# Two-layer gated convolution, recurrent attention and pooling network over token blocks

A Trainium2 kernel in Tile, and a series of changes to it. Each change is traced through the code, then its result is given.

The kernel walks blocks of up to 384 tokens through phases A to E, passing intermediates between phases through DRAM tiles such as `cvD`, `ybD`, `gluD` and `gateD`. `split_w` and `split_h` cut each operand into a high and a low F32R part, and `gemm_A` and `gemm_B` accumulate three TensorE passes over eight K tiles. Weights, activations and staging data rotate through the tags `w`, `h` and `st` with 12, 12 and 2 slots, and `trt` alternates two PSUM tags of one slot each. Once `PIN["on"]` is set, `tc.keep_in_program_order` holds every `mmul` and `mtr` on TensorE behind the last TensorE instruction traced before it, be it an unpinned matmul of `ada_sum`. In phase C a full block has six units; `PrepC` prepares the next block beside them, and from the second block on `background` advances `per_unit` steps after a unit, which is 1 here because the prompt gives more than eight blocks.

## The inputs

The reference program's inputs, by name, type and shape:

~~~text
x_prompt: float32 [1, 4096, 1024]
x_sample: float32 [1, 32, 1024]
c_prompt: float32 [1, 1024]
c_sample: float32 [1, 1024]
state_conv: float32 [1, 1, 30, 512]
state_gla: float32 [1, 1, 4, 64, 128]
state_pool: float32 [1, 1, 15, 1024]
norm_g: float32 [2, 1024]
ada_w: float32 [2, 1024, 3072]
ada_b: float32 [2, 3072]
ev_w_in: float32 [1, 1024, 3088]
ev_conv_w: float32 [1, 31, 512]
ev_conv_b: float32 [1, 512]
ev_ln_g: float32 [1, 512]
ev_ln_b: float32 [1, 512]
ev_gate_w2: float32 [1, 16, 256]
ev_gate_b: float32 [1, 256]
ev_head_g: float32 [1, 512]
ev_w_out: float32 [1, 1024, 1024]
od_w_in: float32 [1, 1024, 2048]
od_group_w: float32 [1, 4, 256, 256]
od_group_b: float32 [1, 1024]
od_scale: float32 [1, 1024]
od_w_out: float32 [1, 1024, 1024]
final_g: float32 [1024]
~~~

## The kernel

This version passes the check below. Parts that the changes do not touch are left out, as marked.

~~~python
from contextlib import ExitStack
import concourse.bass as bass
import concourse.tile as tile
from concourse import mybir
from concourse.masks import make_identity
from concourse._compat import with_exitstack
F32 = mybir.dt.float32
F32R = mybir.dt.float32r
BF16 = mybir.dt.bfloat16
U8 = mybir.dt.uint8
AF = mybir.ActivationFunctionType
ALU = mybir.AluOpType
PSUM = bass.MemoryType.PSUM
P = 128
D = 1024
KT = D // P
TB = 384
EPS = 1e-6
CW = 31
CP = CW - 1
PP = 15
WINS = (2, 4, 8, 16)
TAU = 1.0 / 16.0
SLOT = 2112
# ... lines 25 to 33 left out
):
    nc = tc.nc
    L = x_prompt.shape[1]
    NS = x_sample.shape[1]
# ... lines 38 to 60 left out
    NB = len(blocks)
    LB = blocks[-1]
    assert LB.np % P == 0 and LB.np > 0 and L % P == 0
    def rows(ap_p, ap_s, blk, c0, n, seq):
        if seq:
            return ap_s[0, 0:n, :]
        return ap_p[0, blk.start + c0:blk.start + c0 + n, :]
    cst = ctx.enter_context(tc.tile_pool(name="cst", bufs=1))
    wp = ctx.enter_context(tc.tile_pool(name="wp", bufs=12))
    hp = ctx.enter_context(tc.tile_pool(name="hp", bufs=12))
    stg = ctx.enter_context(tc.tile_pool(name="stg", bufs=2))
    sm = ctx.enter_context(tc.tile_pool(name="sm", bufs=3))
    pp = ctx.enter_context(tc.tile_pool(name="pp", bufs=1, space=PSUM))
    turn = {"m": 0, "t": 0}
    def mm(shape, name):
        t = pp.tile(shape, F32, tag=f"m{turn['m']}", name=name, bufs=2)
        turn["m"] = (turn["m"] + 1) % 3
        return t
    def trt(shape, name):
        t = pp.tile(shape, F32, tag=f"t{turn['t']}", name=name, bufs=1)
        turn["t"] = (turn["t"] + 1) % 2
        return t
    def dr(shape, name):
        return tc.dram_tile(shape, F32, name=name)
# ... lines 85 to 93 left out
    def split_w(w, st, nk, n):
        nc.scalar.activation(w[:, 0], st, AF.Copy)
        nc.vector.tensor_tensor(out=w[:, 1], in0=st, in1=w[:, 0].bitcast(F32), op=ALU.subtract)
    def wslot(name):
        return wp.tile([P, SLOT], F32R, tag="w", name=name)
    def load_wB(src, name, pool=None):
        st = stg.tile([P, KT, P], F32, tag="st", name=f"st_{name}")
        nc.sync.dma_start(st, src)
        t = wslot(f"w_{name}") if pool is None else pool.tile([P, 2 * KT * P], F32R, tag="wx", name=f"w_{name}", bufs=4)
        w = t[:, 0:2 * KT * P].rearrange("p (s k n) -> p s k n", s=2, k=KT)
        split_w(w, st, KT, P)
        return w
    def load_wA(src, name, n):
        st = stg.tile([P, 2, n], F32, tag="st", name=f"st_{name}")
        nc.sync.dma_start(st, src)
        t = wslot(f"w_{name}")
        w = t[:, 0:4 * n].rearrange("p (s k n) -> p s k n", s=2, k=2)
        split_w(w, st, 2, n)
        return w
    def split_h(src, n, name, hi_act, xpool=None):
        if xpool is None:
            h = hp.tile([P, 2, TB], F32R, tag="h", name=name)
        else:
            h = xpool[0].tile([P, 2, TB], F32R, tag="hx", name=name, bufs=xpool[1])
        if hi_act:
            nc.scalar.activation(h[:, 0, :n], src, AF.Copy)
        else:
            nc.vector.tensor_copy(h[:, 0, :n], src)
        nc.vector.tensor_tensor(out=h[:, 1, :n], in0=src, in1=h[:, 0, :n].bitcast(F32), op=ALU.subtract)
        return h
    PASS = ((0, 0), (0, 1), (1, 0))
    PIN = {"on": False}
    def mmul(*args, **kw):
        ins = nc.tensor.matmul(*args, **kw)
        if PIN["on"]:
            tc.keep_in_program_order(ins)
    def mtr(*args):
        ins = nc.tensor.transpose(*args)
        if PIN["on"]:
            tc.keep_in_program_order(ins)
    EARLY = (0, 1, 2, 3, 4, 5, 6, 7)
    LATE = (6, 7, 0, 1, 2, 3, 4, 5)
    def gemm_B(ps, w, h, n, ks=EARLY):
        m = 0
        for k in ks:
            for (wi, hi) in PASS:
                mmul(ps[:, :n], w[:, wi, k, :], h[k][:, hi, :n], start=(m == 0), stop=(m == 3 * KT - 1))
                m += 1
    def gemm_A(ps, h, c0, n, wf, cols, ks=EARLY):
        m = 0
        for k in ks:
            for (hi, wi) in PASS:
                mmul(ps[:n, :cols], h[k][:, hi, c0:c0 + n], wf(k, wi), start=(m == 0), stop=(m == 3 * KT - 1))
                m += 1
    def rstd_pool(out, ss, n, m, inv, name):
        t = sm.tile([P, m], F32, tag=f"rt{m}", name=f"rt_{name}")
        nc.gpsimd.tensor_scalar(out=t[:n], in0=ss, scalar1=inv, scalar2=EPS, op0=ALU.mult, op1=ALU.add)
        nc.gpsimd.tensor_tensor(out=out, in0=t[:n], in1=mhalf[:n, 0:m], op=ALU.pow)
    ident = cst.tile([P, P], F32, name="ident")
    make_identity(nc, ident)
    mhalf = cst.tile([P, 16], F32, name="mhalf")
    nc.gpsimd.memset(mhalf, -0.5)
    trif = hp.tile([P, P], F32, tag="h", name="trif")
# ... lines 157 to 159 left out
    tri = cst.tile([P, 2, P], U8, name="tri")
    for j in range(2):
        nc.vector.tensor_copy(tri[:, j, :], trif)
    scm = cst.tile([P, TB], F32, name="scm")
# ... lines 164 to 166 left out
    ones = cst.tile([P, 1], F32, name="ones")
    nc.gpsimd.memset(ones, 1.0)
    cinv = cst.tile([P, 16], F32, name="cinv")
    for t in range(16):
        nc.gpsimd.memset(cinv[:, t:t + 1], 1.0 / (t + 1))
    NR = 114
    R_C, R_AB, R_NG, R_CB, R_LG, R_LB, R_HG, R_GRB, R_SC, R_GB = 0, 16, 64, 80, 84, 88, 92, 96, 104, 112
    cv = cst.tile([P, P], F32, name="cv")
    cs = cst.tile([P, KT, 2], F32, name="cs")
    mod = [cst.tile([P, 2, 24], F32, name=f"mod{l}") for l in range(2)]
    gsc = [cst.tile([P, 2, 8], F32, name=f"gsc{l}") for l in range(2)]
    gbs = cst.tile([P, 8], F32, name="gbs")
    cwt = cst.tile([P, 4, CW], F32, name="cwt")
    stc = cst.tile([P, 4, CP], F32, name="stc")
    ust = cst.tile([P, 8, PP], F32, name="ust")
    gw2 = cst.tile([16, 256], F32, name="gw2")
    nc.sync.dma_start(gw2, ev_gate_w2[0])
    rs1 = cst.tile([P, gt], F32, name="rs1")
    def ada_cols(l, c0, ps, nm):
        m0 = c0 // P
        nc.vector.tensor_tensor(
            out=mod[l][:, :, m0:m0 + nm].rearrange("p s m -> p m s"), in0=ps,
            in1=cv[:, R_AB + 24 * l + m0:R_AB + 24 * l + m0 + nm].unsqueeze(2).to_broadcast([P, nm, 2]),
            op=ALU.add)
    def ada_pe(l, c0, aw, pool):
        ps = trt([2, 256], f"ps_ar{l}_{c0}")
        for k in range(KT):
            nc.tensor.matmul(ps, cs[:, k, :], aw[:, k, :], start=(k == 0), stop=(k == KT - 1))
        r = pool.tile([2, 256], F32, tag="ar", name=f"ar{l}_{c0}", bufs=1)
        nc.scalar.activation(r, ps, AF.Copy)
        ps = trt([P, 2, 2], f"ps_ac{l}_{c0}")
        for m in range(2):
            nc.tensor.transpose(ps[:, m, :], r[:, m * P:(m + 1) * P], ident[:2, :2])
        ada_cols(l, c0, ps, 2)
    def ada_acc(acc, first, w, k):
        for s in range(2):
            if first:
                nc.vector.tensor_scalar(out=acc[:, s, :], in0=w, scalar1=cs[:, k, s:s + 1], scalar2=None, op0=ALU.mult)
            else:
                nc.vector.scalar_tensor_tensor(out=acc[:, s, :], in0=w, scalar=cs[:, k, s:s + 1], in1=acc[:, s, :],
                                               op0=ALU.mult, op1=ALU.add)
    def ada_sum(l, c0, acc, n, pool):
        if c0 < 2048:
            ps = trt([P, n // P, 2], f"ps_as{l}_{c0}")
            for m in range(n // P):
                for s in range(2):
                    nc.tensor.matmul(ps[:, m, s:s + 1], acc[:, s, m * P:(m + 1) * P], ones[:, 0:1], start=True, stop=True)
            ada_cols(l, c0, ps, n // P)
        else:
            for s in range(2):
                br = pool.tile([1, n], F32, tag="br", name=f"br{l}_{c0}{s}", bufs=1)
                nc.sync.dma_start(br, ada_b[l, c0:c0 + n].unsqueeze(0))
                ps = trt([1, n], f"ps_ag{l}_{c0}{s}")
                nc.tensor.matmul(ps, ones[:, 0:1], acc[:, s, :], start=True, stop=True)
                nc.vector.tensor_tensor(out=br, in0=ps, in1=br, op=ALU.add)
                nc.sync.dma_start(gateD[l][s:s + 1, c0 - 2048:c0 - 2048 + n], br)
    def ada_dve(l, c0, aw, pool):
        acc = pool.tile([P, 2, 256], F32, tag="acc", name=f"acc{l}_{c0}", bufs=1)
        for k in range(KT):
            ada_acc(acc, k == 0, aw[:, k, :], k)
        ada_sum(l, c0, acc, 256, pool)
    def ada_back(l, c0, pool):
        acc = pool.tile([P, 2, 512], F32, tag="acc", name=f"acc{l}_{c0}", bufs=1)
        for kp in range(4):
            st = stg.tile([P, 2, 512], F32, tag="st", name=f"aw{l}_{c0}{kp}")
            nc.sync.dma_start(st, ada_w[l].rearrange("(k p) n -> p k n", p=P)[:, 2 * kp:2 * kp + 2, c0:c0 + 512])
            for q in range(2):
                ada_acc(acc, kp == 0 and q == 0, st[:, q, :], 2 * kp + q)
        yield
        yield
        yield
        ada_sum(l, c0, acc, 512, pool)
        yield
    def ada_scale(l):
        nc.vector.scalar_tensor_tensor(
            out=gsc[l], in0=mod[l][:, :, 8:16], scalar=1.0,
            in1=cv[:, R_NG + 8 * l:R_NG + 8 * l + 8].unsqueeze(1).to_broadcast([P, 2, 8]),
            op0=ALU.add, op1=ALU.mult)
    def prepB(blk, xpool=None):
        hs = []
        for kp in range(4):
            hf = stg.tile([P, 2, TB], F32, tag="st", name=f"hfB{blk.i}_{kp}")
            nc.sync.dma_start(hf[:, :, :blk.n], hfD[blk.i][:, 2 * kp:2 * kp + 2, :])
            for q in range(2):
                hs.append(split_h(hf[:, q, :blk.n], blk.n, f"hB{blk.i}_{kp}{q}", True,
                                  (xpool, 2) if kp == 3 and xpool is not None else None))
        return hs
    odin = od_w_in[0].rearrange("(k p) n -> p k n", p=P)
    spT = cst.tile([P, 8, 16], F32, name="spT")
    folds = {}
    def fold_load(g):
        wv = wp.tile([P, KT, 256], F32, tag="w", name=f"wvf{g}")
        nc.sync.dma_start(wv, odin[:, :, g * 256:(g + 1) * 256])
        gw = hp.tile([P, 2, 256], F32, tag="h", name=f"gw{g}")
        nc.sync.dma_start(gw, od_group_w[0, g].rearrange("(k p) n -> p k n", p=P))
        folds[g] = wv, gw
    def fold(g):
        wv, gw = folds[g]
        wT = wp.tile([P, 2, D], F32, tag="w", name=f"wvT{g}")
        for ck in range(2):
            for q in range(2):
# ... lines 268 to 270 left out
                nc.scalar.activation(wT[:, ck, q * 512:(q + 1) * 512], ps, AF.Copy)
                yield
        wo = wp.tile([P, KT, 256], F32, tag="w", name=f"wvo{g}")
        for kp in range(4):
# ... lines 275 to 279 left out
            nc.scalar.activation(wo[:, 2 * kp:2 * kp + 2, :], ps, AF.Copy)
            yield
        nc.sync.dma_start(wvD[g], wo)
        ps = mm([P, 2, 16], f"ps_us{g}")
# ... lines 284 to 287 left out
        for m in range(2):
            j = 2 * g + m
            nc.vector.tensor_scalar(out=ust[:, j, :], in0=ps[:, m, 0:PP], scalar1=cv[:, R_SC + j:R_SC + j + 1],
                                    scalar2=None, op0=ALU.mult)
        yield
    win = ev_w_in[0].rearrange("(k p) n -> p k n", p=P)
    def load_x(blk, src, pool):
        xs = []
        for i, (c0, n, seq) in enumerate(blk.subs):
            xt = pool.tile([P, D], F32, tag="x", name=f"x_{blk.i}_{i}", bufs=3)
            nc.sync.dma_start(xt[:n], src(blk, i, c0, n, seq))
            xs.append(xt)
        return xs
    def modT(blk, xs, l, k, pool, tag, lname):
        ps = trt([P, TB], f"pst_{lname}{blk.i}_{k}")
        for (c0, n, seq), xt in zip(blk.subs, xs):
            nc.tensor.transpose(ps[:, c0:c0 + n], xt[:n, k * P:(k + 1) * P], ident[:n, :n])
        hf = pool.tile([P, TB], F32, tag=tag, name=f"hf_{lname}{blk.i}_{k}")
        for (c0, n, seq) in blk.segs:
            nc.scalar.activation(hf[:, c0:c0 + n], ps[:, c0:c0 + n], AF.Identity,
                                 scale=gsc[l][:, seq, k:k + 1], bias=mod[l][:, seq, k:k + 1])
        return hf
    def conv(items):
        for (out, src, c, w) in items:
            nc.vector.tensor_scalar(out=out[:, :w], in0=src[:, 0:w], scalar1=cwt[:, c, 0:1],
                                    scalar2=cv[:, R_CB + c:R_CB + c + 1], op0=ALU.mult, op1=ALU.add)
        for j in range(1, CW):
            for (out, src, c, w) in items:
                nc.vector.scalar_tensor_tensor(out=out[:, :w], in0=src[:, j:j + w], scalar=cwt[:, c, j:j + 1],
                                               in1=out[:, :w], op0=ALU.mult, op1=ALU.add)
    def conv_store(blk, co, c):
        nc.sync.dma_start(cvD[blk.i][c][:, 0:blk.np], co[:, 0:blk.np])
        if blk.last:
            nc.sync.dma_start(cvD[blk.i][c][:, blk.np:blk.n], co[:, blk.np + CP:blk.n + CP])
    GW = TB + CP
    with tc.tile_pool(name="A", bufs=2, reuse_waits="tile") as ap_:
        vc = hp.tile([P, P], F32, tag="h", name="vc")
        nc.sync.dma_start(vc[0:8, :], c_prompt[0].rearrange("(r p) -> r p", p=P))
        nc.sync.dma_start(vc[8:16, :], c_sample[0].rearrange("(r p) -> r p", p=P))
        vr = hp.tile([P, P], F32, tag="h", name="vr")
# ... lines 328 to 338 left out
        for i, c0 in enumerate((0, 1024, 256, 1280, 512, 1536, 768, 1792)):
            aw = wp.tile([P, KT, 256], F32, tag="w", name=f"aw0_{c0}")
# ... lines 341 to 344 left out
        spr = stg.tile([PP, D], F32, tag="st", name="spr")
# ... lines 346 to 349 left out
        nc.vector.tensor_tensor(out=gbs, in0=cv[:, R_GRB:R_GRB + 8], in1=cv[:, R_SC:R_SC + 8], op=ALU.mult)
        xsrc0 = lambda blk, i, c0, n, seq: rows(x_prompt, x_sample, blk, c0, n, seq)
        def prep0_load(blk):
            xs = load_x(blk, xsrc0, ap_)
            for i, ((c0, n, seq), xt) in enumerate(zip(blk.subs, xs)):
                junk = ap_.tile([P, D], BF16, tag="junk", name=f"junk{blk.i}_{i}", bufs=1)
                ss = sm.tile([P, 1], F32, tag="ss", name=f"ss{blk.i}_{i}")
                nc.scalar.activation(junk[:n], xt[:n], AF.Square, accum_out=ss[:n])
                r = sm.tile([P, 1], F32, tag="r", name=f"r{blk.i}_{i}")
                rstd_pool(r[:n], ss[:n], n, 1, 1.0 / D, f"{blk.i}_{i}")
                nc.scalar.activation(xt[:n], xt[:n], AF.Copy, scale=r[:n])
            return xs
        def prep0(blk, xs, k):
            hf = modT(blk, xs, 0, k, ap_, "hf", "a")
            nc.sync.dma_start(hfD[blk.i][:, k, :], hf[:, :blk.n])
            return split_h(hf[:, :blk.n], blk.n, f"h0_{blk.i}_{k}", True, (ap_, 3) if k >= 6 else None)
        xs = prep0_load(blocks[0])
        for c0 in range(0, 1024, 256):
            ada_pe(0, 1024 + c0, adw[1024 + c0], ap_)
            ada_dve(0, c0, adw[c0], ap_)
        ada_scale(0)
        ps = trt([P, 8, 16], "ps_sp")
# ... lines 372 to 374 left out
        cw_r = hp.tile([CW, 512], F32, tag="h", name="cw_r")
        nc.sync.dma_start(cw_r, ev_conv_w[0])
        sc_r = hp.tile([CP, 512], F32, tag="h", name="sc_r")
# ... lines 378 to 395 left out
        def load_B(idx):
            e = bord[idx]
            if e[0] == "wv":
                kp = e[1]
                wBn[e[0], kp] = load_wv(kp)
            else:
                wBn[e[0], e[1]] = load_wB(win[:, :, e[2]:e[2] + P], f"{e[0]}{e[1]}")
        def load_wv(kp):
            st = stg.tile([P, 2, 528], F32, tag="st", name=f"st_wv{kp}")
            nc.sync.dma_start(st[:, :, 0:512], win[:, 2 * kp:2 * kp + 2, 2048:2560])
            nc.sync.dma_start(st[:, :, 512:528], win[:, 2 * kp:2 * kp + 2, 3072:3088])
            t = wslot(f"w_wv{kp}")
            w = t.rearrange("p (s k n) -> p s k n", s=2, k=2)
            split_w(w, st, 2, 528)
            return w
        back = [lambda c0=c0: list(ada_back(0, c0, ap_)) for c0 in (2048, 2560)]
        quota = -(-len(back) // (NB - 1))
        ghal = ap_.tile([P, 4, CP], F32, name="ghal", bufs=1)
        hs = [prep0(blocks[0], xs, k) for k in range(KT)]
# ... lines 415 to 417 left out
        for blk in blocks:
# ... lines 419 to 422 left out
            for idx, (kind, c, col) in enumerate(order):
                if blk.i == 0:
                    wA[kind, c] = load_wB(win[:, :, col:col + P], f"a{kind}{c}")
                if idx == 2 and blk.i + 1 < NB:
                    xs = prep0_load(blocks[blk.i + 1])
                if idx == 4 and blk.last:
                    hB = prepB(blocks[0])
                if 3 <= idx < 11 and blk.i + 1 < NB:
                    nxt.append(prep0(blocks[blk.i + 1], xs, idx - 3))
                ps = mm([P, TB], f"psA{blk.i}_{idx}")
                gemm_B(ps, wA[kind, c], hs, n, LATE if idx == len(order) - 1 else EARLY)
                if kind == "glu":
                    th = ap_.tile([P, TB], F32, tag="th", name=f"th{blk.i}_{c}")
                    nc.scalar.activation(th[:, :n], ps[:, :n], AF.Tanh, scale=0.5)
                    sig[c] = th
                elif kind == "val":
                    av = ap_.tile([P, TB], F32, tag="av", name=f"av{blk.i}_{c}")
                    nc.scalar.activation(av[:, :n], ps[:, :n], AF.Copy, scale=0.5)
                    g = ap_.tile([P, GW], F32, tag="g", name=f"g{blk.i}_{c}", bufs=4)
                    if blk.i == 0:
                        nc.vector.memset(g[:, 0:CP], 0.0)
                    else:
                        nc.vector.tensor_copy(g[:, 0:CP], ghal[:, c, :])
                    off = CP
                    for (c0, m, seq) in blk.segs:
# ... lines 448 to 452 left out
                        off += m
                    if not blk.last:
                        nc.vector.tensor_copy(ghal[:, c, :], g[:, TB:TB + CP])
                    w = off - CP
                    if c < 2:
                        convs.append((g, c, w))
                    else:
                        nc.sync.dma_start(gluD[blk.i][:, c - 2, :], g[:, 0:off])
                    if blk.last:
                        for (a, dst) in ((blk.np, ncv_p), (off - CP, ncv_s)):
                            ps2 = trt([P, P], f"ps_ncv{c}_{a}")
                            nc.tensor.transpose(ps2[:CP, :], g[:, a:a + CP], ident)
                            o = ap_.tile([CP, P], F32, tag="ncv", name=f"ncv{c}_{a}")
                            nc.vector.tensor_copy(o, ps2[:CP, :])
                            nc.sync.dma_start(dst[0, 0, :, c * P:(c + 1) * P], o)
                else:
                    sgt = ap_.tile([P, TB], F32, tag="sgt", name=f"sgt{blk.i}_{c}")
# ... lines 470 to 473 left out
            for _ in range(quota):
                if back:
                    back.pop(0)()
            items = []
            for (g, c, w) in convs:
                items.append((ap_.tile([P, TB], F32, tag="co", name=f"co{blk.i}_{c}"), g, c, w))
# ... lines 480 to 483 left out
    class PrepC:
        def __init__(self, blk, pool, xpool, tag):
            self.blk, self.pool, self.tag = blk, pool, tag
            n = blk.n
            self.cvt = pool.tile([P, 4, TB], F32, tag="cv", name=f"cvC{blk.i}", bufs=1)
            for c in range(4):
                nc.sync.dma_start(self.cvt[:, c, :n], cvD[blk.i][c])
            self.hs = [None] * 8
            self.xn = {}
            self.xpool = xpool
            self.yb((0, 1))
        def yb(self, heads):
            blk, n = self.blk, self.blk.n
            for h in heads:
                yb = stg.tile([P, TB], F32, tag="st", name=f"ybC{blk.i}_{h}")
                nc.sync.dma_start(yb[:, :n], ybD[blk.i][:, h, :])
                self.hs[4 + h] = split_h(yb[:, :n], n, f"hC{blk.i}_{4 + h}", True,
                                         (self.xpool, 2) if h >= 2 and self.xpool is not None else None)
        def ps(self, shape, name):
            return trt(shape, name) if self.tag is None else pp.tile(shape, F32, tag=self.tag, bufs=2, name=name)
        def ln(self, i):
            if i >= len(self.blk.subs):
                return
            c0, m, seq = self.blk.subs[i]
            nm = f"{self.blk.i}_{i}"
            ps = self.ps([P, 512], f"psln{nm}")
            for c in range(4):
                mtr(ps[:m, c * P:(c + 1) * P], self.cvt[:, c, c0:c0 + m], ident)
            st = sm.tile([P, 6], F32, tag="bns", name=f"bns{nm}")
            nc.vector.bn_stats(st[:m], ps[:m])
            mv = sm.tile([P, 2], F32, tag="bna", name=f"bna{nm}")
            nc.vector.bn_aggr(mv[:m], st[:m])
            r = sm.tile([P, 1], F32, tag="r", name=f"rC{nm}")
            rstd_pool(r[:m], mv[:m, 1:2], m, 1, 1.0, f"C{nm}")
            t = self.pool.tile([P, 512], F32, tag="xn", name=f"xn{nm}", bufs=3)
            nc.vector.tensor_scalar(out=t[:m], in0=ps[:m], scalar1=mv[:m, 0:1], scalar2=r[:m],
                                    op0=ALU.subtract, op1=ALU.mult)
            self.xn[i] = t
        def back(self, c):
            blk, n = self.blk, self.blk.n
            sgt = self.pool.tile([P, TB], F32, tag="sg", name=f"sgC{blk.i}_{c}", bufs=2)
            nc.sync.dma_start(sgt[:, :n], sgD[blk.i][:, c, :])
            ps = self.ps([P, TB], f"pslb{blk.i}_{c}")
            for i, (c0, m, seq) in enumerate(blk.subs):
                mtr(ps[:, c0:c0 + m], self.xn[i][:m, c * P:(c + 1) * P], ident[:m, :m])
            ya = self.pool.tile([P, TB], F32, tag="ya", name=f"ya{blk.i}_{c}", bufs=1)
            nc.scalar.activation(ya[:, :n], ps[:, :n], AF.Silu, scale=cv[:, R_LG + c:R_LG + c + 1],
                                 bias=cv[:, R_LB + c:R_LB + c + 1])
            nc.vector.tensor_tensor(out=ya[:, :n], in0=ya[:, :n], in1=sgt[:, :n], op=ALU.mult)
            self.hs[c] = split_h(ya[:, :n], n, f"hC{blk.i}_{c}", True)
    wout = ev_w_out[0].rearrange("(k p) n -> p k n", p=P)
    wC = {}
    def load_C(idx):
        nh, kp = idx // 4, idx % 4
        wC[nh, kp] = load_wA(wout[:, 2 * kp:2 * kp + 2, nh * 512:(nh + 1) * 512], f"c{nh}{kp}", 512)
    PIN["on"] = True
    with ExitStack() as bctx:
        bp = bctx.enter_context(tc.tile_pool(name="B", bufs=1, reuse_waits="tile"))
        b1ctx = ExitStack()
        b1 = b1ctx.enter_context(tc.tile_pool(name="B1", bufs=1, reuse_waits="tile"))
        attm = []
        for r in range(4):
            t = bp.tile([P, 2, P], F32, name=f"attm{r}")
            nc.vector.memset(t, 0.0)
            attm.append(t)
        Sinit = bp.tile([P, 2, P], F32, tag="Sr", name="Sr_init", bufs=2)
        nc.vector.memset(Sinit, 0.0)
        exinit = bp.tile([P, 2, 4], F32, tag="ex2", name="ex2_init", bufs=2)
        nc.vector.memset(exinit, 1.0)
        G = {"S": Sinit, "ex2": exinit, "col": 3}
        class Rec:
            def __init__(self, blk, qt, kt, vt, g, fsc, ex2):
                self.blk, self.qt, self.kt, self.vt, self.g, self.fsc, self.ex2 = blk, qt, kt, vt, g, fsc, ex2
                self.St, self.po, self.on, self.kA, self.ku = {}, {}, {}, {}, {}
            def sub(self, i):
                c0, m, seq = self.blk.subs[i]
                return c0, m, seq, f"{self.blk.i}_{i}"
            def att(self, i):
                if i >= len(self.blk.subs):
                    return
                c0, m, seq, nm = self.sub(i)
                pa = [pp.tile([P, 2, P], F32, tag=("m1", "m1", "m2")[i], bufs=2, name=f"psat{nm}{par}") for par in range(2)]
# ... lines 566 to 572 left out
            def kT(self, i):
                if i >= len(self.blk.subs):
                    return
                c0, m, seq, nm = self.sub(i)
                ku = pp.tile([P, 4, P], F32, tag="t1", name=f"psku{nm}")
                for j in range(2):
                    mtr(ku[:m, j, :], self.kt[:, j, c0:c0 + m], ident)
                kA = bp.tile([P, 2, P], F32, tag="kA", name=f"kA{nm}")
                nc.scalar.activation(kA[:m], ku[:m, 0:2, :], AF.Copy)
                self.kA[i], self.ku[i] = kA, ku
                if seq:
                    fin = bp.tile([P, 2, P], F32, tag="yb", name="fin_p")
# ... lines 585 to 587 left out
                    G["S"] = bp.tile([P, 2, P], F32, tag="Sr", name="Sr_s", bufs=2)
                    nc.sync.dma_start(G["S"], state_gla[0, 0].rearrange("(j r) d v -> (r d) j v", j=2))
                St = bp.tile([P, 2, P], F32, tag="St", name=f"St{nm}", bufs=2)
                for j in range(2):
                    nc.vector.tensor_scalar(out=St[:, j, :], in0=G["S"][:, j, :], scalar1=self.fsc[:, j, i:i + 1],
                                            scalar2=None, op0=ALU.mult)
                self.St[i] = St
            def upd(self, i):
                if i >= len(self.blk.subs):
                    return
                c0, m, seq, nm = self.sub(i)
# ... lines 599 to 605 left out
                G["S"] = bp.tile([P, 2, P], F32, tag="Sr", name=f"Sr{nm}", bufs=2)
                nc.vector.tensor_tensor(out=G["S"], in0=pu, in1=self.St[i], op=ALU.add)
                if seq:
                    fin = bp.tile([P, 2, P], F32, tag="yb", name="fin_s")
# ... lines 610 to 612 left out
            def out(self, i):
                if i >= len(self.blk.subs):
                    return
                c0, m, seq, nm = self.sub(i)
                po = [pp.tile([P, 2, P], F32, tag=("m2", "m1", "m2")[i], bufs=2, name=f"pso{nm}{par}") for par in range(2)]
# ... lines 618 to 626 left out
                ss4 = sm.tile([P, 2, 2], F32, tag="ss4", name=f"ss4{nm}")
                junk = bp.tile([P, P], BF16, tag="junkB", name=f"junkB{nm}")
# ... lines 629 to 631 left out
                r4 = sm.tile([P, 2, 2], F32, tag="r4", name=f"r4{nm}")
                rstd_pool(r4[:m].rearrange("p a b -> p (a b)"), ss4[:m].rearrange("p a b -> p (a b)"), m, 4, 1.0 / P,
                          f"B{nm}")
                on = bp.tile([P, 512], F32, tag="on", name=f"on{nm}")
# ... lines 636 to 640 left out
            def turn(self, i):
                if i >= len(self.blk.subs):
                    return
                c0, m, seq, nm = self.sub(i)
                ps = pp.tile([P, 4, P], F32, tag="t0", name=f"psoT{nm}")
                for h in range(4):
                    mtr(ps[:, h, :m], self.on[i][:m, h * P:(h + 1) * P], ident[:m, :m])
                yb = bp.tile([P, 4, P], F32, tag="yb", name=f"yb{nm}")
                nc.vector.tensor_tensor(out=yb[:, :, :m], in0=ps[:, :, :m], in1=self.g[:, :, c0:c0 + m], op=ALU.mult)
                nc.sync.dma_start(ybD[self.blk.i][:, :, c0:c0 + m], yb[:, :, :m])
        def v_unit(blk, hs, vt, lrt, i, half):
            if i >= len(blk.subs):
                return
            c0, m, seq = blk.subs[i]
            ps = pp.tile([P, 264], F32, tag="m0", bufs=2, name=f"psv{blk.i}_{i}{half}")
# ... lines 656 to 662 left out
            if half == 0:
                nc.scalar.activation(vt[i][:m, 0:264], ps[:m, :], AF.Copy)
            else:
                nc.scalar.activation(lrt[:m, i, :], ps[:m, 248:264], AF.Copy)
                nc.scalar.activation(vt[i][:m, 264:512], ps[:m, 0:248], AF.Copy)
        def conv_B(blk):
            items = []
            for c in (2, 3):
                gl = bp.tile([P, GW], F32, tag=f"gl{c}", name=f"glB{blk.i}_{c}")
                w = blk.n + (CP if blk.last else 0)
                nc.sync.dma_start(gl[:, :w + CP], gluD[blk.i][:, c - 2, :])
                items.append((bp.tile([P, TB], F32, tag=f"co{c}", name=f"coB{blk.i}_{c}"), gl, c, w))
            conv(items)
            for (co, gl, c, w) in items:
                conv_store(blk, co, c)
        prev = None
        nop = lambda *a: None
        hs = hB
        for blk in blocks:
            pa, pk, pu, po, pt = (prev.att, prev.kT, prev.upd, prev.out, prev.turn) if prev else (nop,) * 5
            n = blk.n
            nsub = len(blk.subs)
            def two(t):
                return t[:, 0:2 * n].rearrange("p (j n) -> p j n", j=2)
            vt = [bp.tile([P, 512], F32, tag="vt", name=f"vt{blk.i}_{i}", bufs=4) for i in range(nsub)]
            lrt = b1.tile([P, 3, 16], F32, tag="lrt", name=f"lrt{blk.i}")
# ... lines 689 to 701 left out
            ps = pp.tile([P, TB], F32, tag="m0", bufs=2, name=f"pslr{blk.i}")
            for i, (c0, m, seq) in enumerate(blk.subs):
                mtr(ps[:16, c0:c0 + m], lrt[:m, i, :], ident[:m, :m])
            lrT = b1.tile([16, TB], F32, tag="be", name=f"lrT{blk.i}")
            nc.scalar.activation(lrT[:, :n], ps[:16, :n], AF.Copy)
            g = bp.tile([P, 4, TB], F32, tag="bg", name=f"bg{blk.i}")
            def gate_unit(h, ks=EARLY):
                e = b1.tile([P, TB], F32, tag="be", name=f"be{blk.i}_{h}")
                ps = pp.tile([P, TB], F32, tag="m0", bufs=2, name=f"psg{blk.i}_{h}")
                gemm_B(ps, wBn["bg", h], hs, n, ks)
                nc.scalar.activation(e[:, :n], ps[:, :n], AF.Exp, scale=-1.0)
                nc.scalar.activation(g[:, h, :n], ps[:, :n], AF.Copy, scale=cv[:, R_HG + h:R_HG + h + 1])
                nc.scalar.activation(e[:, :n], e[:, :n], AF.Ln, bias=1.0)
                nc.scalar.activation(e[:, :n], e[:, :n], AF.Exp, scale=-1.0)
                nc.vector.tensor_tensor(out=g[:, h, :n], in0=g[:, h, :n], in1=e[:, :n], op=ALU.mult)
            azt = b1.tile([P, 2 * TB], F32, tag="az", name=f"az{blk.i}")
            mzt = b1.tile([P, 2 * TB], F32, tag="mz", name=f"mz{blk.i}")
            Bt = b1.tile([P, 2 * TB], F32, tag="Bt", name=f"Bt{blk.i}")
            gate_unit(0)
            for j in range(2):
                ps = pp.tile([P, TB], F32, tag="m1", bufs=2, name=f"psz{blk.i}_{j}")
                mmul(ps[:, :n], gw2[:, j * P:(j + 1) * P], lrT[:, :n], start=True, stop=True)
                gb = cv[:, R_GB + j:R_GB + j + 1]
                nc.scalar.activation(two(azt)[:, j, :], ps[:, :n], AF.Abs, bias=gb)
                mz_ins = nc.vector.tensor_scalar(out=two(mzt)[:, j, :], in0=ps[:, :n], scalar1=gb, scalar2=0.0,
                                                 op0=ALU.add, op1=ALU.min)
            pt(2)
            af, mf = azt[:, 0:2 * n], mzt[:, 0:2 * n]
            if blk.i == 0:
                pre = tc.keep_in_program_order(nc.scalar.preload_act_table_set("natural_log_exp_and_others"))
                with tc.issue_after(pre.ins):
                    nc.scalar.activation(af, af, AF.Exp, scale=-1.0)
            else:
                nc.scalar.activation(af, af, AF.Exp, scale=-1.0)
            nc.scalar.activation(af, af, AF.Ln, bias=1.0)
# ... lines 737 to 740 left out
            ex1 = bp.tile([P, 2, 3], F32, tag="ex1", name=f"ex1{blk.i}")
            ex2 = bp.tile([P, 2, 4], F32, tag="ex2", name=f"ex2{blk.i}", bufs=2)
# ... lines 743 to 751 left out
            fsc = bp.tile([P, 2, 3], F32, tag="fsc", name=f"fsc{blk.i}", bufs=2)
# ... lines 753 to 757 left out
            Eq = bp.tile([P, 2 * TB], F32, tag="Eq", name=f"Eq{blk.i}")
            Ek = bp.tile([P, 2 * TB], F32, tag="Ek", name=f"Ek{blk.i}")
# ... lines 760 to 762 left out
            gate_unit(2)
            nxt = None
            if blk.i + 1 < NB:
                nxt = prepB(blocks[blk.i + 1], b1)
            qt, kt = two(Eq), two(Ek)
            for j in range(2):
                ps = pp.tile([P, TB], F32, tag="m0", bufs=2, name=f"psk{blk.i}_{j}")
                gemm_B(ps, wBn["k", j], hs, n)
                nc.vector.tensor_tensor(out=kt[:, j, :], in0=ps[:, :n], in1=kt[:, j, :], op=ALU.mult)
            for j in range(2):
                ps = pp.tile([P, TB], F32, tag="m0", bufs=2, name=f"psq{blk.i}_{j}")
                gemm_B(ps, wBn["q", j], hs, n)
                nc.vector.scalar_tensor_tensor(out=qt[:, j, :], in0=ps[:, :n], scalar=0.125, in1=qt[:, j, :],
                                               op0=ALU.mult, op1=ALU.mult)
            gate_unit(3, LATE)
            if prev:
                with tc.issue_after(prev.mark):
                    conv_B(prev.blk)
            prev = Rec(blk, qt, kt, vt, g, fsc, ex2)
            prev.mark = mz_ins.ins
            if blk.last:
                for idx in range(8):
                    load_C(idx)
            hs = nxt
        b1ctx.close()
        cectx = ExitStack()
        ce = cectx.enter_context(tc.tile_pool(name="CE", bufs=1, reuse_waits="tile", side="right"))
        nxtC = PrepC(blocks[0], ce, None, "m0")
        nxtC.yb((2, 3))
        pa, pk, pu, po, pt = prev.att, prev.kT, prev.upd, prev.out, prev.turn
        pa(0), pk(0), nxtC.ln(0), pu(0), pa(1), nxtC.ln(1), pk(1), po(0), nxtC.ln(2), pu(1), po(1)
        nxtC.back(0), pk(2), pa(2), nxtC.back(1), pu(2), pt(0), po(2), pt(1), nxtC.back(2), nxtC.back(3), pt(2)
        with tc.issue_after(prev.mark):
            conv_B(prev.blk)
    wD = {}
    dord = []
    for j in range(8):
        dord += [("u", j), ("g", j)]
    def load_D(idx, pool=None):
        kind, j = dord[idx]
        if kind == "u":
            src = wvD[j // 2][:, :, (j % 2) * P:(j % 2 + 1) * P]
        else:
            src = odin[:, :, D + j * P:D + (j + 1) * P]
        wD[kind, j] = load_wB(src, f"d{kind}{j}", pool)
    xp = ctx.enter_context(tc.tile_pool(name="xp", bufs=3, reuse_waits="tile"))
    xsrc1 = lambda blk, i, c0, n, seq: x1D[blk.i][i]
    halo = cst.tile([P, 8, PP], F32, name="halo")
    nc.vector.memset(halo, 0.0)
    def prepD_load(blk):
        xs = load_x(blk, xsrc1, xp)
        for i, ((c0, n, seq), xt) in enumerate(zip(blk.subs, xs)):
            nc.scalar.activation(xt[:n], xt[:n], AF.Copy, scale=rs1[:n, blk.gt + i:blk.gt + i + 1])
        return xs
    def prepD(blk, xs, k):
        hf = modT(blk, xs, 1, k, stg, "st", "d")
        return split_h(hf[:, :blk.n], blk.n, f"h1_{blk.i}_{k}", True)
    with tc.tile_pool(name="C", bufs=2, reuse_waits="tile") as cp:
        grow = cp.tile([P, 2, D], F32, name="grow0", bufs=1)
        for s in range(2):
            nc.sync.dma_start(grow[:, s, :], gateD[0][s, :].partition_broadcast(P))
        def background():
            for c0 in range(0, 3072, 512):
                yield from ada_back(1, c0, cp)
            ada_scale(1)
            for g in (2, 3):
                fold_load(g)
                yield
                yield from fold(g)
        bg = background()
        per_unit = 1 if NB > 8 else 8
        for blk in blocks:
            xs = load_x(blk, xsrc0, xp)
            cur = nxtC
            nxtC = PrepC(blocks[blk.i + 1], ce, cp, None) if not blk.last else None
            units = [(i, nh) for i in range(len(blk.subs)) for nh in range(2)]
            for u, (i, nh) in enumerate(units):
                c0, m, seq = blk.subs[i]
                xt = xs[i]
                ps = mm([P, 512], f"psC{blk.i}_{i}{nh}")
                gemm_A(ps, cur.hs, c0, m, lambda k, wi: wC[nh, k // 2][:, wi, k % 2, :], 512,
                       LATE if u == len(units) - 1 else EARLY)
                cols = slice(nh * 512, (nh + 1) * 512)
                t = cp.tile([P, 512], F32, tag="pg", name=f"pgC{blk.i}_{i}{nh}")
                nc.vector.tensor_tensor(out=t[:m], in0=ps[:m], in1=grow[:m, seq, cols], op=ALU.mult)
                nc.vector.tensor_tensor(out=xt[:m, cols], in0=t[:m], in1=xt[:m, cols], op=ALU.add)
                if nh == 1:
                    nc.sync.dma_start(x1D[blk.i][i], xt[:m])
                    junk = cp.tile([P, D], BF16, tag="junk", name=f"junkC{blk.i}_{i}", bufs=1)
                    ss = sm.tile([P, 1], F32, tag="ss", name=f"ssC{blk.i}_{i}")
                    nc.scalar.activation(junk[:m], xt[:m], AF.Square, accum_out=ss[:m])
                    rstd_pool(rs1[:m, blk.gt + i:blk.gt + i + 1], ss[:m], m, 1, 1.0 / D, f"C1{blk.i}_{i}")
                if nxtC:
                    if u == len(units) - 1:
                        nxtC.yb((2, 3))
                    if u < 3:
                        nxtC.ln(u)
                    if u == 3:
                        nxtC.back(0), nxtC.back(1)
                    if u == 4:
                        nxtC.back(2), nxtC.back(3)
                    if len(units) == 4 and u == 3:
                        nxtC.back(2), nxtC.back(3)
                for _ in range(per_unit if blk.i else 0):
                    next(bg, None)
            if blk.i == NB - 2:
                for _ in bg:
# ... lines 870 to 880 left out
    def load_E(idx):
        nh, kp = idx // 4, idx % 4
        wE[nh, kp] = load_wA(wout1[:, 2 * kp:2 * kp + 2, nh * 512:(nh + 1) * 512], f"e{nh}{kp}", 512)
    MR = PP + NS
    wR = {}
    def rv_load(nh, kp):
        wR[nh, kp] = load_wA(odin[:, 2 * kp:2 * kp + 2, nh * 512:(nh + 1) * 512], f"r{nh}{kp}", 512)
    def rv_gemm(nh, hs):
        ps = mm([P, 512], f"psrv{nh}")
        gemm_A(ps, hs, LB.np - PP, MR, lambda k, wi: wR[nh, k // 2][:, wi, k % 2, :], 512)
        o = xp.tile([MR, 512], F32, tag="x", name=f"rvo{nh}")
        nc.scalar.activation(o, ps[:MR, :], AF.Copy)
        nc.sync.dma_start(npl_p[0, 0, :, nh * 512:(nh + 1) * 512], o[0:PP, :])
        nc.sync.dma_start(npl_s[0, 0, :, nh * 512:(nh + 1) * 512], o[MR - PP:MR, :])
    UW = TB + PP
    with tc.tile_pool(name="D", bufs=2, reuse_waits="tile") as dp:
# ... lines 897 to 899 left out
        for blk in blocks:
            n = blk.n
            nxt = []
            w = n + (PP if blk.last else 0)
            for idx, (kind, j) in enumerate(dord):
                if idx == 2 and blk.i + 1 < NB:
                    xs = prepD_load(blocks[blk.i + 1])
                if 6 <= idx < 14 and blk.i + 1 < NB:
                    nxt.append(prepD(blocks[blk.i + 1], xs, idx - 6))
                ps = mm([P, TB], f"psD{blk.i}_{idx}")
                gemm_B(ps, wD[kind, j], hs, n)
                if kind == "u":
                    wn = WINS[j // 2]
                    u = dp.tile([P, UW], F32, tag="u", name=f"u{blk.i}_{j}")
                    nc.vector.tensor_copy(u[:, 0:PP], halo[:, j, :])
                    off = PP
                    for (c0, m, seq) in blk.segs:
# ... lines 917 to 921 left out
                        off += m
                    if not blk.last:
                        nc.vector.tensor_copy(halo[:, j, :], u[:, TB:TB + PP])
                    s, lo, step = u, 0, 1
                    while step < wn:
                        t = dp.tile([P, UW], F32, tag="s", name=f"s{blk.i}_{j}_{step}")
# ... lines 928 to 931 left out
                    pt = dp.tile([P, UW], F32, tag="p", name=f"p{blk.i}_{j}", bufs=1)
# ... lines 933 to 938 left out
                else:
                    sgt = dp.tile([P, TB], F32, tag="sg", name=f"sgD{blk.i}_{j}")
                    nc.scalar.activation(sgt[:, :n], ps[:, :n], AF.Silu)
                    y1 = sgt
                    for (c0, m, seq) in blk.segs:
                        a = PP + c0 + (PP if seq else 0)
                        nc.vector.scalar_tensor_tensor(out=y1[:, c0:c0 + m], in0=pt[:, a:a + m], scalar=gbs[:, j:j + 1],
                                                       in1=sgt[:, c0:c0 + m], op0=ALU.add, op1=ALU.mult)
# ... lines 947 to 959 left out
    with tc.tile_pool(name="E", bufs=2, reuse_waits="tile") as ep:
        grow = ep.tile([P, 2, D], F32, name="grow1", bufs=1)
        for s in range(2):
            nc.sync.dma_start(grow[:, s, :], gateD[1][s, :].partition_broadcast(P))
        fg = ep.tile([P, D], F32, name="fg", bufs=1)
        nc.sync.dma_start(fg, final_g.partition_broadcast(P))
        def prepE(blk):
            hs = []
            for kp in range(4):
                t = stg.tile([P, 2, TB], F32, tag="st", name=f"y1E{blk.i}_{kp}")
                nc.sync.dma_start(t[:, :, :blk.n], y1D[blk.i][:, 2 * kp:2 * kp + 2, :])
                for q in range(2):
                    hs.append(split_h(t[:, q, :blk.n], blk.n, f"hE{blk.i}_{kp}{q}", True))
            return hs
        hs = prepE(blocks[0])
        for blk in blocks:
            xs = load_x(blk, xsrc1, xp)
            nxt = None
            if blk.i + 1 < NB:
                nxt = prepE(blocks[blk.i + 1])
            for i, (c0, m, seq) in enumerate(blk.subs):
                xt = xs[i]
                for nh in range(2):
                    ps = mm([P, 512], f"psE{blk.i}_{i}{nh}")
                    gemm_A(ps, hs, c0, m, lambda k, wi: wE[nh, k // 2][:, wi, k % 2, :], 512)
                    cols = slice(nh * 512, (nh + 1) * 512)
                    t = ep.tile([P, 512], F32, tag="pg", name=f"pgE{blk.i}_{i}{nh}")
                    nc.vector.tensor_tensor(out=t[:m], in0=ps[:m], in1=grow[:m, seq, cols], op=ALU.mult)
                    nc.vector.tensor_tensor(out=xt[:m, cols], in0=t[:m], in1=xt[:m, cols], op=ALU.add)
                junk = ep.tile([P, D], BF16, tag="junk", name=f"junkE{blk.i}_{i}", bufs=1)
                ss = sm.tile([P, 1], F32, tag="ss", name=f"ssE{blk.i}_{i}")
                nc.scalar.activation(junk[:m], xt[:m], AF.Square, accum_out=ss[:m])
                r = sm.tile([P, 1], F32, tag="r", name=f"rE{blk.i}_{i}")
# ... lines 993 to 996 left out
_INS = ["x_prompt", "x_sample", "c_prompt", "c_sample", "state_conv", "state_gla", "state_pool",
# ... lines 998 to 1000 left out
def outs_of(inputs):
    xp, xs = inputs["x_prompt"].shape, inputs["x_sample"].shape
    sc, sg, sp = inputs["state_conv"].shape, inputs["state_gla"].shape, inputs["state_pool"].shape
    return [xp, xs, sc, sg, sp, sc, sg, sp]
def kernel(**inputs):
    import numpy as np
    import concourse.bacc as bacc
    from concourse.bass_utils import run_bass_kernel_spmd
    nc = bacc.Bacc("TRN2", target_bir_lowering=False, num_devices=1)
    arrays, args = {}, []
    for name in _INS:
        a = np.ascontiguousarray(inputs[name])
        arrays[f"in_{name}"] = a
        args.append(nc.dram_tensor(f"in_{name}", a.shape, mybir.dt.from_np(a.dtype), kind="ExternalInput").ap())
    shapes = outs_of(inputs)
    for i, shape in enumerate(shapes):
        args.append(nc.dram_tensor(f"out_{i}", shape, F32, kind="ExternalOutput").ap())
# ... lines 1018 to 1022 left out
~~~

## The check

Each version is built for the chip and then run in the instruction-level simulator with its race detector on. The run must end, and the outputs must be finite and agree with the reference within bounds. A version can fail by a data race (a PSUM bank conflict among them), a semaphore race, a deadlock, NaN or inf, wrong values, a read of memory that it has not written, or a refusal by the build. The simulator fills memory that was never written with NaN and refuses most reads of bytes that still belong to an earlier tile. Tile gives a tile its slot at its first write; tiles of one tag take their slots in the order in which the code first writes them, while other ready work may be reordered; a deadlock over slots is found when the kernel is built.

## Change 1, to the kernel above

~~~diff
--- before.py
+++ after.py
@@ -408,7 +408,7 @@
             w = t.rearrange("p (s k n) -> p s k n", s=2, k=2)
             split_w(w, st, 2, 528)
             return w
-        back = [lambda c0=c0: list(ada_back(0, c0, ap_)) for c0 in (2048, 2560)]
+        back = [lambda c0=c0: ada_back(0, c0, ap_) for c0 in (2048, 2560)]
         quota = -(-len(back) // (NB - 1))
         ghal = ap_.tile([P, 4, CP], F32, name="ghal", bufs=1)
         hs = [prep0(blocks[0], xs, k) for k in range(KT)]
~~~

The change drops the `list(...)` around `ada_back(0, c0, ap_)` in the `back` lambdas and leaves `ada_back` itself as it was. Two things are to be checked: whether `back.pop(0)()` executes the body of `ada_back`, and whether every column of `gateD[0]` is written before `grow0` is loaded from it.

`ada_back` still contains four `yield` statements, so calling it creates a generator and executes none of its body. Each lambda in `back` returns that generator, and `back.pop(0)()` discards the value. The `st` loads, the `ada_acc` chain and `ada_sum(l, c0, acc, 512, pool)` for layer 0 at c0 = 2048 and 2560 are thus not traced. Layer 1 is unaffected, since `yield from ada_back(1, c0, cp)` iterates its generator.

The gate is written in the else branch of `ada_sum`, by `nc.sync.dma_start(gateD[l][s:s + 1, c0 - 2048:c0 - 2048 + n], br)`. The two skipped calls were to write 2 rows of 512 columns each, together columns 0 to 1023 of `gateD[0]`. `ada_pe(0, 1024 + c0, ...)` and `ada_dve(0, c0, ...)` stay below column 2048 and end in `ada_cols`, which writes `mod[0]`.

Phase C then loads `grow0` with `gateD[0][s, :].partition_broadcast(P)` for both s. Every element of that load comes from DRAM that was never written, which the simulator fills with NaN. A chip would multiply by stale HBM bytes, so the fault is real there too.

Verdict: it produces NaN or inf.

Result: the version produced NaN or inf.

~~~text
NonfiniteError: gateD0_211 has 131072 nan elements, 100%
~~~

## Change 2, to the kernel above

~~~diff
--- before.py
+++ after.py
@@ -232,11 +232,7 @@
             nc.sync.dma_start(st, ada_w[l].rearrange("(k p) n -> p k n", p=P)[:, 2 * kp:2 * kp + 2, c0:c0 + 512])
             for q in range(2):
                 ada_acc(acc, kp == 0 and q == 0, st[:, q, :], 2 * kp + q)
-        yield
-        yield
-        yield
         ada_sum(l, c0, acc, 512, pool)
-        yield
     def ada_scale(l):
         nc.vector.scalar_tensor_tensor(
             out=gsc[l], in0=mod[l][:, :, 8:16], scalar=1.0,
@@ -408,7 +404,7 @@
             w = t.rearrange("p (s k n) -> p s k n", s=2, k=2)
             split_w(w, st, 2, 528)
             return w
-        back = [lambda c0=c0: list(ada_back(0, c0, ap_)) for c0 in (2048, 2560)]
+        back = [lambda c0=c0: ada_back(0, c0, ap_) for c0 in (2048, 2560)]
         quota = -(-len(back) // (NB - 1))
         ghal = ap_.tile([P, 4, CP], F32, name="ghal", bufs=1)
         hs = [prep0(blocks[0], xs, k) for k in range(KT)]
@@ -792,8 +788,6 @@
         pa, pk, pu, po, pt = prev.att, prev.kT, prev.upd, prev.out, prev.turn
         pa(0), pk(0), nxtC.ln(0), pu(0), pa(1), nxtC.ln(1), pk(1), po(0), nxtC.ln(2), pu(1), po(1)
         nxtC.back(0), pk(2), pa(2), nxtC.back(1), pu(2), pt(0), po(2), pt(1), nxtC.back(2), nxtC.back(3), pt(2)
-        with tc.issue_after(prev.mark):
-            conv_B(prev.blk)
     wD = {}
     dord = []
     for j in range(8):
@@ -823,7 +817,8 @@
             nc.sync.dma_start(grow[:, s, :], gateD[0][s, :].partition_broadcast(P))
         def background():
             for c0 in range(0, 3072, 512):
-                yield from ada_back(1, c0, cp)
+                ada_back(1, c0, cp)
+                yield
             ada_scale(1)
             for g in (2, 3):
                 fold_load(g)
@@ -863,7 +858,7 @@
                         nxtC.back(2), nxtC.back(3)
                     if len(units) == 4 and u == 3:
                         nxtC.back(2), nxtC.back(3)
-                for _ in range(per_unit if blk.i else 0):
+                for _ in range(per_unit if blk.i or u < 4 else 0):
                     next(bg, None)
             if blk.i == NB - 2:
                 for _ in bg:
~~~

The change makes `ada_back` a plain function, removes the `conv_B(prev.blk)` call after the B loop, and lets `background` advance during the first four units of the first block. Two things are to be checked: whether `conv_B` still runs for every block whose `cvD` a `PrepC` reads, and whether `ada_sum` can obtain and release its `trt` slots between the pinned transposes of `nxtC.ln` and `nxtC.back`.

In the B loop `conv_B(prev.blk)` stands before `prev = Rec(blk, qt, kt, vt, g, fsc, ex2)`, so iteration b convolves block b - 1. Iterations 1 to NB - 1 cover blocks 0 to NB - 2. Block NB - 1 becomes `prev` only after the last such call, and the call behind the loop that served it is deleted. Phase A puts only `c < 2` into `convs`; channels 2 and 3 go to `gluD` for `conv_B`. Channels 2 and 3 of `cvD[NB - 1]` therefore stay unwritten.

At block NB - 2 of phase C, `PrepC` for the last block runs `nc.sync.dma_start(self.cvt[:, c, :n], cvD[blk.i][c])` for c = 0 to 3. At c = 2 it reads never-written DRAM: NaN in the simulator, stale bytes on a chip.

The `trt` place holds. In block 0 heads 0 and 1 bring `h` to 8 + 2 of 12, so `st` drains without TensorE; `back(0)` and `back(1)` fill slots 11 and 12. Each of the four `ada_sum` tiles depends on earlier work only, and `ada_cols` frees it. The NaN load decides.

Verdict: it produces NaN or inf.

Result: the version produced NaN or inf.

~~~text
NonfiniteError: cvD10_2_139 has 36864 nan elements, 100%
~~~

## Change 3, to the kernel above

~~~diff
--- before.py
+++ after.py
@@ -232,11 +232,7 @@
             nc.sync.dma_start(st, ada_w[l].rearrange("(k p) n -> p k n", p=P)[:, 2 * kp:2 * kp + 2, c0:c0 + 512])
             for q in range(2):
                 ada_acc(acc, kp == 0 and q == 0, st[:, q, :], 2 * kp + q)
-        yield
-        yield
-        yield
         ada_sum(l, c0, acc, 512, pool)
-        yield
     def ada_scale(l):
         nc.vector.scalar_tensor_tensor(
             out=gsc[l], in0=mod[l][:, :, 8:16], scalar=1.0,
@@ -408,7 +404,7 @@
             w = t.rearrange("p (s k n) -> p s k n", s=2, k=2)
             split_w(w, st, 2, 528)
             return w
-        back = [lambda c0=c0: list(ada_back(0, c0, ap_)) for c0 in (2048, 2560)]
+        back = [lambda c0=c0: ada_back(0, c0, ap_) for c0 in (2048, 2560)]
         quota = -(-len(back) // (NB - 1))
         ghal = ap_.tile([P, 4, CP], F32, name="ghal", bufs=1)
         hs = [prep0(blocks[0], xs, k) for k in range(KT)]
@@ -775,11 +771,9 @@
                 nc.vector.scalar_tensor_tensor(out=qt[:, j, :], in0=ps[:, :n], scalar=0.125, in1=qt[:, j, :],
                                                op0=ALU.mult, op1=ALU.mult)
             gate_unit(3, LATE)
-            if prev:
-                with tc.issue_after(prev.mark):
-                    conv_B(prev.blk)
+            with tc.issue_after(mz_ins.ins):
+                conv_B(blk)
             prev = Rec(blk, qt, kt, vt, g, fsc, ex2)
-            prev.mark = mz_ins.ins
             if blk.last:
                 for idx in range(8):
                     load_C(idx)
@@ -792,8 +786,6 @@
         pa, pk, pu, po, pt = prev.att, prev.kT, prev.upd, prev.out, prev.turn
         pa(0), pk(0), nxtC.ln(0), pu(0), pa(1), nxtC.ln(1), pk(1), po(0), nxtC.ln(2), pu(1), po(1)
         nxtC.back(0), pk(2), pa(2), nxtC.back(1), pu(2), pt(0), po(2), pt(1), nxtC.back(2), nxtC.back(3), pt(2)
-        with tc.issue_after(prev.mark):
-            conv_B(prev.blk)
     wD = {}
     dord = []
     for j in range(8):
@@ -823,7 +815,8 @@
             nc.sync.dma_start(grow[:, s, :], gateD[0][s, :].partition_broadcast(P))
         def background():
             for c0 in range(0, 3072, 512):
-                yield from ada_back(1, c0, cp)
+                ada_back(1, c0, cp)
+                yield
             ada_scale(1)
             for g in (2, 3):
                 fold_load(g)
@@ -863,7 +856,7 @@
                         nxtC.back(2), nxtC.back(3)
                     if len(units) == 4 and u == 3:
                         nxtC.back(2), nxtC.back(3)
-                for _ in range(per_unit if blk.i else 0):
+                for _ in range(per_unit if blk.i or u < 4 else 0):
                     next(bg, None)
             if blk.i == NB - 2:
                 for _ in bg:
~~~

The change makes `ada_back` a plain function, has each B iteration run `conv_B(blk)` behind its own `mz_ins`, and advances `background` during the first block's first four units. Two things are to be checked: whether `ada_sum` gets its `st` data and `trt` slots without waiting on later pinned `nxtC` work, and whether `conv_B` writes channels 2 and 3 of every `cvD` before `PrepC` reads them.

The matmuls of `ada_sum` need `acc`, which needs four `st` loads, and the next pinned matmul follows the last of them. In block 0, heads 0 and 1 pass through `st` into `h`: eight tiles of `cur.hs` plus two make 10 of 12, so `st` drains without TensorE. The steps at u = 0 to 3 take c0 = 0 to 1536, one `trt` tile each, freed by `ada_cols`. At u = 3, `back(0)` and `back(1)` take `h` slots 11 and 12, so their `ya` and `trt` tiles drain before c0 = 1536 needs one. `back(2)` at u = 4 wants a thirteenth, but the transposes of `back(3)` find the `trt` slot of c0 = 1536 free and no step follows them in block 0, so u = 5 runs and frees `cur.hs`. Steps 2048 and 2560 come at u = 0 and 1 of block 1, where `cur.hs` holds six `h` slots. `fold_load(2)` adds one `h` tile at u = 2, so there only the `split_h` of `back(3)`, not its transposes, waits for u = 5. `yb((2, 3))` follows a block's last `gemm_A`, which frees `hx`.

Every B iteration now calls `conv_B(blk)`, so `conv_store` covers channels 2 and 3 of all NB blocks, from `gluD` written in phase A. `mz_ins` is traced earlier in the same iteration, so its edge points backwards. Each `PrepC` is traced after the loop, and its `cvD` loads are tracked as dependent on those stores.

Verdict: it passes the check.

Result: the version passed the check.
